# A change to a kernel

A Trainium2 kernel in raw Bass. Each change is traced through the code before it is run; then its result is given, and at the end why.

## The inputs

From the reference program:

~~~python
D_MODEL = 1024
BATCH = 1
SEQ = 256
DEPTH = 1
CHUNK = 64
SSM_INNER = 1024
SSM_HEAD_DIM = 64
SSM_HEADS = SSM_INNER // SSM_HEAD_DIM
SSM_GROUPS = 2
SSM_STATE = 128
SSM_CONV = 4
SSM_CONV_DIM = SSM_INNER + 2 * SSM_GROUPS * SSM_STATE
LRU_WIDTH = 1024
LRU_BLOCKS = 16
LRU_BLOCK = LRU_WIDTH // LRU_BLOCKS
LRU_CONV = 4
LRU_C = 8.0
FFN_DIM = 3072
FFN_CONV = 3
N_BRANCHES = 2
RMS_EPS = 1e-6
IN_SPLITS = (
    SSM_INNER,
    SSM_INNER + SSM_CONV_DIM,
    SSM_INNER + SSM_CONV_DIM + SSM_HEADS,
    SSM_INNER + SSM_CONV_DIM + SSM_HEADS + LRU_WIDTH,
    SSM_INNER + SSM_CONV_DIM + SSM_HEADS + 2 * LRU_WIDTH,
)
N_IN = SSM_INNER + SSM_CONV_DIM + SSM_HEADS + 2 * LRU_WIDTH + N_BRANCHES * D_MODEL
N_BRANCH = 4
BRANCH_W = D_MODEL // 2
DN_HEADS = 4
DN_DK = BRANCH_W // DN_HEADS
DN_DV = BRANCH_W // DN_HEADS
DN_CHUNK = 64
CONV_W = 4
GM_GROUPS = 4
GM_CH = BRANCH_W // GM_GROUPS
GM_CHUNK = 128
SW_HEADS = 8
SW_KV_HEADS = 2
SW_HD = BRANCH_W // SW_HEADS
def setup_inputs(seed=0):
    out = dict(first_inputs(seed))
    for name, value in second_inputs(seed + 1).items():
        if name != "x":
            out[name + "_2"] = value
    return out
def setup_inputs(seed=0):
    import zlib
    import numpy as np
    out = dict(_drawn_inputs(seed))
    spreads = {}
    factors = {'lru_br': 27.634,
     'lru_bi': 8.0,
     'gate_b': 7.344,
     'ffn_conv_b': 2.719,
     'norm_mem_2': 8.0,
     'gm_norm_2': 15.675,
     'sinks_2': 42.408,
     'a_log_2': 4.158,
     'dt_bias_2': 3.186,
     'dn_norm_2': 8.0,
     'spatial_b_2': 8.0}
    for name, (base, spread) in spreads.items():
        noise = np.random.default_rng([zlib.crc32(name.encode()), seed]).standard_normal(out[name].shape)
        drawn = base * np.exp(spread * noise) if base else spread * noise
        out[name] = __import__('jax').numpy.asarray(drawn.astype(out[name].dtype))
    for name, factor in factors.items():
        out[name] = (out[name] * factor).astype(out[name].dtype)
    return out
~~~

## The kernel

This version passes the check below. Parts that the changes do not touch are left out, as marked.

~~~python
from contextlib import ExitStack
import numpy as np
import concourse.bass as bass
from concourse import mybir
F = mybir.dt.float32
R = mybir.dt.float32r
BF = mybir.dt.bfloat16
I32 = mybir.dt.int32
ALU = mybir.AluOpType
ACT = mybir.ActivationFunctionType
AX = mybir.AxisListType
MUL, ADD, SUB, MAX, MIN = ALU.mult, ALU.add, ALU.subtract, ALU.max, ALU.min
P = 128
T = 256
# ... lines 15 to 44 left out
        for half in range(2):
# ... lines 46 to 75 left out
        for kind, half in STEPS[at]:
# ... lines 77 to 82 left out
        for half in range(2):
# ... lines 84 to 132 left out
    def now(self, *event):
        self.n += 1
        self.at[event] = self.n
        return self.sem, 1
    def of(self, *event):
        return self.sem, self.at.get(event, 1) if Tally.counting else self.at[event]
# ... lines 139 to 152 left out
FIRST, LAST = {}, {}
for _q, (_c, _u) in enumerate(UNITS):
    FIRST.setdefault(STREAM[_c][0], _q)
    LAST[STREAM[_c][0]] = _q
NR, NS = 5, 4
MIDDLE = [name for name, _, _ in STREAM[[s[0] for s in STREAM].index("dnq0"):[s[0] for s in STREAM].index("gt3_0_0")]]
class Walk:
    def __init__(self, split):
        self.split, self.q, self.split_to, self.t, self.lanes = split, 0, 0, 0, []
    def unit(self, ahead=NS - 1):
        q = self.q
        self.q += 1
        while self.split_to <= min(q + ahead, NU - 1):
            self.split(self.split_to)
            self.split_to += 1
        return q
# ... lines 169 to 172 left out
    def four(self, ticks):
        us = [self.unit(3 - j) for j in range(4)]
        for _ in range(ticks):
            self.tick()
        return us
    def tick(self):
        self.t += 1
        for lane in self.lanes:
            next(lane, None)
    def mid(self):
        for lane in self.lanes:
            next(lane, None)
# ... lines 185 to 187 left out
    def cols(self, name, together=False, mid=None):
        assert FIRST[name] == self.q, (name, self.q)
        n = LAST[name] - FIRST[name] + 1
        for j in range(n):
            self.unit(NS - 1 - j if together else NS - 1)
            if mid is not None and j < n - 1:
                mid()
            if not together:
                self.tick()
def pair(name):
    return {"g": name[:5], "u": name[:5], "w": name.split("_")[0], "m": "mv", "v": name[:2]}[name[0]]
def bank_table():
    bank, n = {}, 1
    for name, _, _ in STREAM:
        if name[:2] == "fd" or name == "mk3" or name[:2] in ("gt", "wo", "w2", "vu", "vv", "vz") and name[-1] == "1":
# ... lines 203 to 216 stand in the diff
            for tt in range(2):
                n = (n + 1) % 3
                bank[pair(name), tt] = n
        elif name[:2] == "wo":
            for tt in range(2):
                bank[pair(name), tt] = 3 + 2 * tt + int(name[2])
        elif name == "mk2":
            for tt in range(2):
                bank[pair(name), tt] = 1 + tt
        elif name[:3] == "w2o":
            for tt in range(2):
                bank[pair(name), tt] = {"00": 5, "01": 6, "10": 7}.get(f"{name[3]}{tt}", (n + 1) % 3)
        else:
            n = (n + 1) % 3
            bank[name] = n
    before, had = {}, {}
    for name, b in bank.items():
        before[name] = had.get(b)
        had[b] = name
    return bank, before
BANK, BEFORE = bank_table()
# ... lines 238 to 246 left out
POST_BANK = {"mixpost": [[3, 4], [5, 6]], "fpost": [[4, 5], [6, 7]],
             "post2": [[BANK[f"w2o{c}", tt] for c in range(2)] for tt in range(2)]}
TURN_BANK = {"fpre": [7, 0, 3, 4]}
# ... lines 250 to 264 left out
def build_program(nc, first, gates, ws, par, con, masks, bd, rows, swt, xin, xtok, min_, post, decay, gates2, out):
    ctx = ExitStack()
    with ctx:
        def sb(name, shape, dt=F):
            return ctx.enter_context(nc.sbuf_tensor("t_" + name, shape, dt))
# ... lines 270 to 275 left out
        PB = [ctx.enter_context(nc.psum_tensor(f"bank{i}", [P, 512], F)) for i in range(8)]
        parT, conT = sb("par", [P, NPAR]), sb("con", [P, NCON])
        bdT = sb("bd", [P, 16, P])
        X = sb("x", [P, 8, T])
# ... lines 280 to 290 left out
        ARENA = sb("arena", [P, 90 * 256])
        BR = sb("br", [P, 2, 2048], R)
        def ar(kb, *shape):
            n = 1
            for k in shape:
                n *= k
            v = ARENA[:, kb * 256:kb * 256 + n]
            if len(shape) == 2:
                return v.rearrange("p (a b) -> p a b", a=shape[0])
            if len(shape) == 3:
                return v.rearrange("p (a b c) -> p a b c", a=shape[0], b=shape[1])
            return v
        RAW = [sb(f"raw{i}", [P, 1024]) for i in range(NR)]
# ... lines 304 to 310 stand in the diff
        maskW = sb("maskW", [P, 384], BF)
        maskD = sb("maskD", [P, 128])
        identB = sb("identB", [P, 128], BF)
        INCL, SAME, INCS = cn("incl"), cn("same"), cn("incs")
        PX, PW = sb("px", [P, 1024]), sb("pw", [P, 768])
        MSK = ar(74, 384)
        XBC = ar(0, 12, T)
        XDT = ar(12, 2, 16, 64)
# ... lines 319 to 329 left out
        DEC += [X.rearrange("p k t -> p (k t)")[:, 384 * i:384 * i + 384] for i in range(4)]
# ... lines 331 to 335 left out
        DTS = WH[NS - 1][:, 0:256].rearrange("p (k c) -> p k c", k=8)
        BAW = ar(60, 8, 8)
        BAS = BR[:, 0, 0:128].rearrange("p (k c) -> p k c", k=8)
        YBh, YBl = (BR[:, i, :].rearrange("p (k t) -> p k t", k=8) for i in range(2))
        MEMF, MEMQ = ar(16, 8, T), ar(24, 8, T)
        MG = ar(36, 8, T)
        MP = ar(44, 8, T)
        XT, OT, XS = X.rearrange("p k t -> p (k t)").rearrange("p (a b) -> p a b", a=2), ar(0, 2, 1024), ar(8, 2, 1024)
        POSTW = {"mixpost": ar(76, 1024), "fpost": ar(64, 1024), "post2": ar(70, 1024)}
        MK = ar(40, 4, T)
# ... lines 346 to 351 stand in the diff
        XQ = ar(19, 4, T)
        GU, GV = ar(23, 2, 512), ar(27, 2, 512)
        XZ, SZ, DZ = ar(31, 4, T), ar(35, 4, T), ar(52, 4, T)
        ROW = ar(56, 6, T)
        KT, VB, KBE = ar(62, 2, 4, 128), ar(66, 2, 4, 128), ar(70, 2, 4, 128)
        OTK, ONT = ar(70, 2, 4, 128), ar(66, 2, 4, 128)
        ET = ar(74, 2, 4, 128)
# ... lines 359 to 386 left out
        def half(bank, j):
            return PB[bank][:, T * j:T * j + T]
        def two(bank):
            return PB[bank][:, :].rearrange("p (k t) -> p k t", k=2)
        def heads(bank):
            return PB[bank][:, :].rearrange("p (h e) -> p h e", h=4)
# ... lines 393 to 401 left out
        hi, lo, unit = tally("split_hi"), tally("split_lo"), tally("unit")
        a_xw, d_xw = tally("xw_hi"), tally("xw_lo")
        a_sq, d_add, p_norm, d_rs = tally("norm_square"), tally("norm_add"), tally("norm_sum"), tally("norm_rsqrt")
        d_f, a_hh, d_hl, g_hl = tally("normed"), tally("h_hi"), tally("h_lo"), tally("h_lo2")
        a_ev, d_ev = tally("evac_act"), tally("evac_dve")
        a_cv, d_cv, a_silu = tally("conv_first"), tally("conv_taps"), tally("conv_silu")
# ... lines 408 to 421 left out
        p_xm, a_xm, d_xm = tally("xm_pe"), tally("xm_act"), tally("xm_dve")
        p_sw, a_sw, d_sw = tally("sw_pe"), tally("sw_act"), tally("sw_dve")
        a_br, d_br, g_br = tally("branch_hi"), tally("branch_lo"), tally("branch_lo2")
        p_tok, d_acc, p_m2, a_m2 = tally("tokens_done"), tally("acc"), tally("merged2_turned"), tally("merged2_hi")
        def evacuated(name):
            if name[0] == "turn" and name[1] == "pre2":
                return d_hl.of("pre2", 0, 4 * TILE_BANK[0].index(name[2]) + 3)
# ... lines 429 to 438 stand in the diff
            return d_ev.of(name)
        def unit_done(q):
            return unit.of(q)
        def tokens_done(name, tt):
            return unit.of(LAST[name]) if tt else p_tok.of(name)
        def post_done(tag, tt, c):
            if tt == 0 or (tag, c) == ("fpost", 0):
                return p_tok.of(tag, tt, c)
            return unit.of(LAST["fd11" if tag == "fpost" else {"mixpost": "wo", "post2": "w2o"}[tag] + f"{c}_1"])
# ... lines 448 to 454 left out
        def sp_program(e):
# ... lines 456 to 459 left out
            for i in range(2):
                e.dma_start(X[:, 4 * i:4 * i + 4, :], xin[:, 4 * i:4 * i + 4, :]).then_inc(s_x[i], 16)
# ... lines 462 to 467 left out
            for q in range(NR, NU):
# ... lines 469 to 475 left out
                if q == LAST["g7"] + NS + NR + 2:
# ... lines 477 to 482 left out
                if q == FIRST["fu4"]:
                    e.wait_ge(*d_ev.of("sum", "ps3"))
# ... lines 485 to 489 left out
                if q == 26:
                    e.wait_ge(s_decay[0], 16)
                    e.wait_ge(*unit.of(LAST["xbc5"]))
# ... lines 493 to 513 left out
        def pe_program(e):
            walk = Walk(lambda q: None)
            def three(o, wh, wl, xh, xl, first, last):
                e.matmul(o, wh, xh, start=first, stop=False, skip_group_check=True)
                e.matmul(o, wh, xl, start=False, stop=False, skip_group_check=True)
                return e.matmul(o, wl, xh, start=False, stop=last, skip_group_check=True)
            def mm(o, l, r, st=True, sp=True):
                return e.matmul(o, l, r, start=st, stop=sp, skip_group_check=True)
            def tr(o, i):
                return e.transpose(o, i, ident[0:i.shape[0], 0:i.shape[0]])
            def weights(q, a):
                return [w[q % NS][:, :].rearrange("p (a b) -> p a b", a=a) for w in (WH, WL)]
            def split_ready(q):
                e.wait_ge(*lo.of(q))
            def bank_free(name):
                if BEFORE[name] is not None:
                    e.wait_ge(*evacuated(BEFORE[name]))
            def chunk(name, xh, xl, beside=()):
                b, n = BANK[name], LAST[name] - FIRST[name] + 1
                for j in range(n):
                    q = walk.unit()
                    wh, wl = weights(q, 8)
                    split_ready(q)
                    if j == 0:
                        bank_free(name)
                    for k in range(8):
                        if (j, k) in beside:
                            beside[j, k]()
                        if k == 4:
                            walk.mid()
                        m = three(half(b, j), wh[:, k, :], wl[:, k, :], xh[:, k, :], xl[:, k, :], k == 0, k == 7)
                    m.then_inc(*unit.now(q))
                    walk.tick()
            def chunk_by_units(name, xh, xl, x_ready):
                b = BANK[name]
                for j in range(2):
                    q = walk.unit(NS - 1 - j)
                    wh, wl = weights(q, 8)
                    split_ready(q)
                    if j == 0:
                        bank_free(name)
                    for k in range(8):
                        if j == 0:
# ... lines 557 to 573 stand in the diff
                wh, wl = weights(u, 2)
                for tt in tokens:
                    if first:
                        bank_free((pair(name), tt))
                    o, sl = PB[BANK[pair(name), tt]][:, :], slice(128 * tt, 128 * tt + 128)
                    for kk in range(2):
                        k = k0 + kk
                        m = swapped(o, xh[:, k, sl], xl[:, k, sl], wh[:, kk, :], wl[:, kk, :], first and kk == 0, last and kk == 1)
                    if tt == 0 and last and len(tokens) == 2:
                        m.then_inc(*p_tok.now(name))
                    if tt == 0 and len(tokens) == 2:
                        walk.mid()
                return m
            def swapped(o, xh, xl, wh, wl, first, last):
                mm(o, xh, wh, first, False)
                mm(o, xh, wl, False, False)
                return mm(o, xl, wh, False, last)
            def out_project(names, tag, xh, xl, ready, ticks):
                for n, name in enumerate(names[:2]):
                    for j in range(2):
                        u = walk.unit()
                        split_ready(u)
                        ready(j)
                        turned(name, u, 2 * j, xh, xl, j == 0, False).then_inc(*unit.now(u))
# ... lines 598 to 600 left out
                for tt in range(2):
                    for i, u in enumerate(us):
                        if tt == 0:
                            split_ready(u)
                            ready(2 + i % 2)
                        m = turned(names[2 + i // 2], u, 4 + 2 * (i % 2), xh, xl, False, i % 2 == 1, (tt,))
# ... lines 607 to 650 left out
            def norm_sums_last(tag, bank, sq):
                e.wait_ge(*a_sq.of(tag, 3))
                column_sums(bank, 0, [sq[:, 6, :], sq[:, 7, :]], False, True).then_inc(*p_norm.now(tag, "sum"))
# ... lines 654 to 656 left out
            def norm_spread(tag, bank):
                e.wait_ge(*d_rs.of(tag))
                spread(bank, 0, 0, True).then_inc(*p_norm.now(tag, "row"))
            def ssd_lane():
# ... lines 661 to 674 left out
                mm(PB[6][0:16, 192:320], adt[:, 1, :], INCL[:, :], False, True).then_inc(*p_dt.now("cols"))
                for g in range(2):
# ... lines 677 to 682 left out
                    mm(PB[4][:, T:384], B[:, 128:256], C[:, 128:256]).then_inc(*p_ssd.now("cb", g))
# ... lines 684 to 720 left out
            def lru_lane():
                for k in range(8):
                    yield from walk.until(T_LRU[k])
                    e.wait_ge(*d_cv.of(f"lx{k // 2}"))
# ... lines 725 to 730 left out
                    mm(PB[7][:, T:512], bdT[:, 8 + k, :], XC[:, k, :]).then_inc(*p_lru.now(k))
                yield
            def rows_lane():
# ... lines 734 to 741 left out
                mm(PB[6][:, 24:32], SAME[:, :], SM[:, 152:160]).then_inc(*p_rw.now("gc"))
# ... lines 743 to 748 left out
            def dn_lane():
                q_, k_, v_ = QKV[:, 0:4, :], QKV[:, 4:8, :], QKV[:, 8:12, :]
                def bank(name):
# ... lines 752 to 922 left out
            def sw_lane():
# ... lines 924 to 930 left out
                for n, (i, a_) in enumerate(SW_ORDER):
# ... lines 932 to 939 left out
                    mm(PB[6][:, 128:384], q[:, 128:256], kt, False, True).then_inc(*p_sw.now("s", i, a_))
# ... lines 941 to 948 left out
                    mm(PB[6][:, 128:T], SWV_[:, 1, :], pt[:, T:384], False, True).then_inc(*p_sw.now("o", i, a_))
# ... lines 950 to 962 left out
            def normed(tag):
                def ready(k):
                    e.wait_ge(*(g_hl if k % 2 and tag == "mix" else d_hl).of(tag, k))
                return ready
# ... lines 967 to 990 left out
            for i in range(4, 8):
                chunk(f"g{i}", Hh, Hl)
            walk.tick()
            walk.tick()
            def hidden(q):
                return lambda: e.wait_ge(*d_yb.of(q))
            for i in range(4):
                chunk(f"pl{i}", YBh, YBl, {(0, 2 * q): hidden(q) for q in range(4)} if i == 0 else ())
            e.wait_ge(*d_ya.of(6))
            e.wait_ge(*g_ya.of(7))
            chunk("ps0", Hh, Hl)
            mem_sums()
            chunk("ps1", Hh, Hl)
            norm_spread("mem", 3)
            chunk("ps2", Hh, Hl)
            chunk("ps3", Hh, Hl)
# ... lines 1007 to 1010 left out
            chunk("mk0", Hh, Hl)
            chunk("mk1", Hh, Hl, {(1, 0): turn_rows("fpre", 0), (1, 4): turn_rows("fpre", 1)})
            def down(q):
                for kk in range(2):
                    u = walk.unit()
                    j = 2 * q + kk
                    split_ready(u)
# ... lines 1018 to 1021 left out
                    walk.tick()
            def down_rows(u, j, tt):
                wh, wl = weights(u, 2)
                sl = slice(128 * tt, 128 * tt + 128)
                for c in range(2):
                    m = swapped(PB[POST_BANK["fpost"][tt][c]][:, :], Fh(j)[:, sl], Fl(j)[:, sl], wh[:, c, :], wl[:, c, :], j == 0, j == 23)
                    if j == 23 and c == 0:
                        m.then_inc(*p_tok.now("fpost", tt, 0))
                return m
            def Fh(j):
                return YBh[:, j % 8, :]
            def Fl(j):
# ... lines 1034 to 1042 stand in the diff
            for tt, i in ((0, 0), (0, 1), (1, 0), (0, 2), (0, 3), (1, 1), (1, 2), (1, 3)):
                if tt == 0:
                    split_ready(us[i])
                    e.wait_ge(*(d_fp.of("low") if i == 3 else g_fl.of(20 + i)))
                m = down_rows(us[i], 20 + i, tt)
                if tt == 1:
                    m.then_inc(*unit.now(us[i]))
                elif i == 3:
                    m.then_inc(*p_tok.now("fpost", 0, 1))
            for i in range(2):
                for j in range(2):
                    u = walk.unit()
                    split_ready(u)
# ... lines 1056 to 1058 left out
                    for tt in range(2):
                        m = turned(f"mk{2 + i}", u, 4 * i + 2 * j, Hh, Hl, i == 0 and j == 0, i == 1 and j == 1, (tt,))
# ... lines 1061 to 1063 left out
                    if i == 1:
                        walk.tick()
            turn_tile(1)
            us = walk.four(0)
            for tt in range(2):
                for i, u in enumerate(us):
                    if tt == 0:
                        split_ready(u)
                    e.wait_ge(*d_hl.of("pre2", tt, 2 * i + 1))
                    m = turned(f"vu{i // 2}", u, 2 * i, Hh, Hl, i == 0, i == 3, (tt,))
# ... lines 1074 to 1079 left out
            for k in range(8):
                mm(PB[6][0:16, 0:T], BAS[:, k, :], Hh[:, k, :], k == 0, False)
                m = mm(PB[6][0:8, 0:T], BAS[:, k, 0:8], Hl[:, k, :], False, k == 7)
            m.then_inc(*p_rw.now("ba"))
            for i in range(6):
                chunk(f"dnq{i}", Hh, Hl)
            def rows_of_tokens(name):
                for i in range(2):
                    for j in range(2):
                        u = walk.unit()
                        split_ready(u)
                        turned(f"{name}{i}", u, 4 * i + 2 * j, Hh, Hl, i == 0 and j == 0, i == 1 and j == 1).then_inc(*unit.now(u))
# ... lines 1092 to 1124 left out
        def act_program(e):
            def split(q):
                e.wait_ge(s_raw[q % NR], 16 * (q // NR + 1))
                if q >= NS:
                    e.wait_ge(*unit_done(q - NS))
                e.activation(WH[q % NS][:, :], RAW[q % NR][:, :], ACT.Copy, bias=0.0, scale=1.0).then_inc(*hi.now(q))
# ... lines 1131 to 1133 left out
            def chunk_done(name):
                e.wait_ge(*unit.of(LAST[name]))
            def conv_first(name, tiles, w, nt, taps, bias):
                for src, o, i in tiles:
                    if bias is None:
                        m = act(o, src, ACT.Copy, scale=pc(w, (taps - 1) * nt + i))
                    else:
                        m = act(o, src, ACT.Identity, scale=pc(w, (taps - 1) * nt + i), bias=pc(bias, i))
                m.then_inc(*a_cv.now(name))
            def h_parts(tag, f):
                for k in range(8):
                    e.wait_ge(*d_f.of(tag, k))
                    act(Hh[:, k, :], f[:, k, :], ACT.Copy).then_inc(*a_hh.now(tag, k))
# ... lines 1147 to 1198 left out
            def token_norm(post, pre, q, between):
# ... lines 1200 to 1220 left out
                for k in range(8):
                    if k == kept:
                        chunk_done(last)
                    act(Hh[:, k, :], half(TURN_BANK[pre][k // 2], k % 2), ACT.Copy, scale=pc(pre, k)).then_inc(*a_hh.now(pre, k))
            def conv_lane():
                for i, t in T_SILU.items():
                    yield from walk.until(t)
                    e.wait_ge(*d_cv.of(f"xbc{i}"))
                    x2 = XBC[:, 2 * i:2 * i + 2, :]
                    act(x2, x2, ACT.Silu).then_inc(*a_silu.now(i))
                for j in range(24):
                    yield from walk.until(T_FU[j] + 1)
                    cg = FC[:, 2 * (j % 2), :]
                    e.wait_ge(*d_cv.of(f"fu{j}", 2, 0))
# ... lines 1235 to 1237 left out
                    if j >= 8:
                        e.wait_ge(*unit.of(LAST[f"fd{(j - 8) // 2}"]))
# ... lines 1240 to 1244 left out
                for i in range(6):
                    yield from walk.until(151 + 2 * i)
                    e.wait_ge(*d_cv.of(f"dnq{i}"))
                    qk = QKV[:, 2 * i:2 * i + 2, :]
                    act(qk, qk, ACT.Silu).then_inc(*a_silu.now(f"dnq{i}"))
                yield
            def mem_evac(name, o, i):
                chunk_done(name)
                act(o[:, 2 * i:2 * i + 2, :], two(BANK[name]), ACT.Copy).then_inc(*a_ev.now(name))
# ... lines 1254 to 1386 left out
            def gm_xm_lane():
# ... lines 1388 to 1402 left out
                for gp in range(2):
                    yield from walk.until(196 + 2 * gp)
                    e.wait_ge(*p_gm.of("t", gp))
                    act(BRB[1][0][:, 2 * gp:2 * gp + 2, :], two(7), ACT.Copy).then_inc(*a_br.now(1, gp))
# ... lines 1407 to 1423 left out
            for k in range(8):
                if k % 4 == 0:
                    e.wait_ge(s_x[k // 4], 16)
                act(YBh[:, k, :], X[:, k, :], ACT.Copy, scale=WMIX[:, k:k + 1]).then_inc(*a_xw.now(k))
            split(0)
            for i in range(4):
                act(SC0[:, 2 * i:2 * i + 2, :], X[:, 2 * i:2 * i + 2, :], ACT.Square).then_inc(*a_sq.now("mix", i))
# ... lines 1431 to 1457 left out
            def xbc_first(i):
                name = f"xbc{i}"
                if i >= 4:
                    e.wait_ge(*d_ev.of(name))
# ... lines 1462 to 1472 left out
            for i in range(4):
# ... lines 1474 to 1477 left out
                chunk_done(name)
                conv_first(name, [(half(BANK[name], j), XC[:, 2 * i + j, :], 2 * i + j) for j in range(2)], "lcw", 8, 4, "lcb")
                walk.cols(f"z{i}")
                chunk_done(f"z{i}")
                act(ZS[:, 2 * i:2 * i + 2, :], two(BANK[f"z{i}"]), ACT.Tanh, scale=0.5).then_inc(*a_ev.now("tanh", f"z{i}"))
            for i in range(4):
                walk.cols(f"ly{i}")
                chunk_done(f"ly{i}")
                act(LY[:, 2 * i:2 * i + 2, :], two(BANK[f"ly{i}"]), ACT.Copy).then_inc(*a_ev.now(f"ly{i}"))
            for i in range(4, 8):
                gates(i)
            walk.tick()
            walk.tick()
            for i in range(4):
                walk.cols(f"pl{i}")
                if i == 2:
                    for k in range(8):
                        e.wait_ge(*d_ssd.of("ya", k))
                        act(Hh[:, k, :], XBC[:, k, :], ACT.Copy).then_inc(*a_ya.now(k))
# ... lines 1497 to 1500 left out
            for i in range(4):
                walk.cols(f"ps{i}")
                e.wait_ge(*d_ev.of("sum", f"ps{i}"))
# ... lines 1504 to 1507 left out
            for q in range(4):
                sl = slice(2 * q, 2 * q + 2)
                e.wait_ge(*d_mem.of(2 * q + 1))
                if q == 0:
                    chunk_done("ps3")
                act(Hh[:, sl, :], MEMF[:, sl, :], ACT.Copy).then_inc(*a_mh.now(1, q))
            sqrt_table()
            token_norm("mixpost", "fpre", FIRST["mk0"], lambda: mem_evac("mk0", MK, 0))
            walk.cols("mk0")
            walk.cols("mk1")
            mem_evac("mk1", MK, 1)
# ... lines 1519 to 1529 stand in the diff
            chunk_done("fu23")
            for q in range(4):
                sl = slice(2 * q, 2 * q + 2)
                act(Hh[:, sl, :], MEMF[:, sl, :], ACT.Copy).then_inc(*a_mh.now(2, q))
            e.wait_ge(s_ba, 16)
            second_norm(FIRST["mk2"])
            walk.cols("mk2", True)
            walk.cols("mk3")
            for tt in range(2):
                e.wait_ge(*tokens_done("mk3", tt))
                act(MV[:, tt, :], PB[BANK["mv", tt]][:, :], ACT.Copy).then_inc(*a_ev.now("free", "mv", tt))
            walk.four(0)
            for tk in range(2):
                e.wait_ge(*tokens_done("vu1", tk))
                act(GU[:, tk, :], PB[BANK["vu", tk]][:, :], ACT.Gelu_apprx_tanh).then_inc(*a_ev.now("free", "vu", tk))
                walk.ahead(FIRST["dnq0"] + 2)
            for i in range(6):
                name = f"dnq{i}"
                walk.cols(name)
                chunk_done(name)
                conv_first(name, [(half(BANK[name], j), QKV[:, 2 * i + j, :], 2 * i + j) for j in range(2)], "cw2", 12, 4, None)
            def plain(name, n, dst, f):
                for i in range(n):
                    walk.cols(f"{name}{i}")
                    chunk_done(f"{name}{i}")
                    act(dst[:, 2 * i:2 * i + 2, :], two(BANK[f"{name}{i}"]), f).then_inc(*a_ev.now(f"{name}{i}"))
            def half_tanh(name, dst):
                for i in range(2):
                    walk.cols(f"{name}{i}")
                    chunk_done(f"{name}{i}")
                    act(dst[:, 2 * i:2 * i + 2, :], two(BANK[f"{name}{i}"]), ACT.Tanh, scale=0.5).then_inc(*a_ev.now("tanh", f"{name}{i}"))
            def rows_of_tokens(name, dst, f, event, scale=1.0):
                walk.cols(f"{name}0")
                walk.unit()
                walk.tick()
                walk.unit()
                for tk in range(2):
# ... lines 1567 to 1569 left out
                    act(dst[:, tk, :], PB[BANK[name, tk]][:, :], f, scale=scale).then_inc(*a_ev.now(event, name, tk))
                walk.tick()
# ... lines 1572 to 1579 left out
            act(SWVt[:, 0, :], half(BANK["swkv"], 1), ACT.Copy).then_inc(*a_ev.now("swkv"))
# ... lines 1581 to 1600 left out
            def split_merged(hf, q):
                sl = slice(4 * hf + 2 * q, 4 * hf + 2 * q + 2)
                e.wait_ge(*p_m2.of(hf, q))
                act(Hh[:, sl, :], two(3 + q), ACT.Copy, scale=0.5).then_inc(*a_m2.now(hf, q))
            for at, n in enumerate(ORDER):
                for kind, hf in STEPS[at]:
# ... lines 1607 to 1621 left out
                    for tt in range(2):
# ... lines 1623 to 1629 left out
                        act(GTH[hf][:, tt, :], PB[BANK[name[:5], tt]][:, :], ACT.Tanh, scale=0.5).then_inc(*a_ev.now("free", name[:5], tt))
# ... lines 1631 to 1641 left out
        def dve_program(e):
            def split(q):
                e.wait_ge(*hi.of(q))
                e.tensor_tensor(WL[q % NS][:, :], RAW[q % NR][:, :], WH[q % NS][:, :].bitcast(F), SUB).then_inc(*lo.now(q))
# ... lines 1646 to 1655 left out
            def chunk_done(name):
                e.wait_ge(*unit.of(LAST[name]))
            def taps(name, tiles, w, nt, n):
                for s in range(1, n):
                    for j, (src, o, i) in enumerate(tiles):
                        if s > 1:
                            e.wait_ge(*d_cv.of(name, s - 1, j))
                        elif j == 0:
                            e.wait_ge(*a_cv.of(name))
                        m = stt(o[:, s:T], src[:, 0:T - s], pc(w, (n - 1 - s) * nt + i), o[:, s:T], MUL, ADD)
                        m.then_inc(*(d_cv.now(name) if s == n - 1 and j == len(tiles) - 1 else d_cv.now(name, s, j)))
# ... lines 1667 to 1672 left out
            def rsqrt(tag, rows3, bank, n, total, summed):
                e.wait_ge(*summed)
                ts(rows3[:, 1, 0:n], PB[bank][:, 0:n], 1.0 / total, MUL, EPS, ADD).then_inc(*d_rs.now(tag, "v"))
                newton(tag, rows3, n)
            def newton(tag, rows3, n):
# ... lines 1678 to 1683 left out
                ts(v, v, -0.5, MUL).then_inc(*d_rs.now(tag, "half"))
# ... lines 1685 to 1705 left out
            def h_parts(tag, f, x, w, bank, between):
                e.wait_ge(*p_norm.of(tag, "row"))
                for k in range(9):
                    if k in between:
                        walk.ahead(between[k])
                    if k < 8:
                        stt(f[:, k, :], x[:, k, :], w[:, k:k + 1], PB[bank][:, 0:T], MUL, MUL).then_inc(*d_f.now(tag, k))
                    if k % 2:
                        q = k - 1
                        e.wait_ge(*a_hh.of(tag, q))
                        tt(Hl[:, q, :], f[:, q, :], Hh[:, q, :].bitcast(F), SUB).then_inc(*d_hl.now(tag, q))
# ... lines 1717 to 1720 left out
            def row_rsqrt(tag, kind, tt):
# ... lines 1722 to 1724 left out
                ts(h, s[:, 1:2], b, ADD, -0.5, MUL).then_inc(*d_ns.now(tag, tt, "half"))
# ... lines 1726 to 1745 left out
            def tile_lows(tt, ks):
                for k in ks:
                    e.wait_ge(*a_hh.of("pre2", tt, min(k | 3, 5) if tt == 0 and k < 6 else k | 3))
                    cols = slice(128 * tt, 128 * tt + 128)
                    stt(Hl[:, k, cols], PB[TILE_BANK[tt][k // 4]][:, 128 * (k % 4):128 * (k % 4) + 128], pc("pre2", k),
                        Hh[:, k, cols].bitcast(F), MUL, SUB).then_inc(*d_hl.now("pre2", tt, k))
# ... lines 1752 to 1781 left out
            def token_norm(post, pre, q):
# ... lines 1783 to 1801 left out
                for k in range(8):
                    e.wait_ge(*a_hh.of(pre, k | 1))
                    stt(Hl[:, k, :], half(TURN_BANK[pre][k // 2], k % 2), pc(pre, k), Hh[:, k, :].bitcast(F), MUL, SUB).then_inc(*d_hl.now(pre, k))
# ... lines 1805 to 1830 left out
            def ffn_lane():
                for j in range(24):
                    yield from walk.until(T_FU[j] + 1)
                    e.wait_ge(*a_fg.of(j))
                    e.wait_ge(*d_cv.of(f"fu{j}"))
                    if j >= 2:
                        e.wait_ge(*g_fl.of(j - 2))
                    tt(FF[:, j % 2, :], FC[:, 2 * (j % 2), :], FC[:, 2 * (j % 2) + 1, :], MUL).then_inc(*d_fp.now(j))
# ... lines 1839 to 1842 left out
            def ssd_lane():
# ... lines 1844 to 1898 left out
                for t in range(4):
# ... lines 1900 to 1902 left out
                    e.wait_ge(*d_ev.of(f"z{t}"))
# ... lines 1904 to 2075 left out
            def dn_out_lane():
# ... lines 2077 to 2086 left out
                for i in range(2):
# ... lines 2088 to 2090 left out
                    e.wait_ge(*d_ev.of("dnz1"))
                    stt(QKV[:, sl, :], two(dn_bank(f"ot{i}")), HDNN, DZ[:, sl, :], MUL, MUL).then_inc(*d_dn.now("y", i))
# ... lines 2093 to 2098 left out
            def gm_xm_lane():
# ... lines 2100 to 2119 left out
                for h in range(4):
# ... lines 2121 to 2134 left out
                    e.wait_ge(*d_ev.of("xmz1"))
                    stt(XQ[:, h, :], XZ[:, h, :], 0.5, PB[7][:, 0:T], MUL, MUL).then_inc(*d_xm.now("y", h))
                for gp in range(2):
# ... lines 2138 to 2140 left out
                    tt(yl, two(7), yh.bitcast(F), SUB).then_inc(*d_br.now(1, "low", gp))
                yield
            def sw_lane():
# ... lines 2144 to 2148 left out
                for n, (i_, a_) in enumerate(SW_ORDER):
# ... lines 2150 to 2166 left out
                    e.wait_ge(*d_ev.of("swz1"))
# ... lines 2168 to 2174 left out
            for k in range(8):
                e.wait_ge(*a_xw.of(k))
                stt(YBl[:, k, :], X[:, k, :], WMIX[:, k:k + 1], YBh[:, k, :].bitcast(F), MUL, SUB).then_inc(*d_xw.now(k))
# ... lines 2178 to 2195 left out
            ts(h, v, -0.5, MUL).then_inc(*d_rs.now("mix", "half"))
# ... lines 2197 to 2217 left out
            def xbc_taps(i):
                name = f"xbc{i}"
                src = [half(BANK[name], j) for j in range(2)]
                if i >= 4:
                    tmp = RAWX[i - 4]
                    chunk_done(name)
                    tt(tmp, two(BANK[name]), ROWR.unsqueeze(1).to_broadcast([P, 2, T]), MUL).then_inc(*d_ev.now(name))
# ... lines 2225 to 2232 left out
            for i in range(4):
# ... lines 2234 to 2241 left out
                stt(z2, z2, 1.0, two(BANK[f"z{i}"]), ADD, MUL).then_inc(*d_ev.now(f"z{i}"))
# ... lines 2243 to 2246 left out
            walk.tick()
            walk.tick()
            for i in range(4):
                walk.cols(f"pl{i}")
                if i == 2:
                    for k in range(0, 8, 2):
                        e.wait_ge(*a_ya.of(k))
                        tt(Hl[:, k, :], XBC[:, k, :], Hh[:, k, :].bitcast(F), SUB).then_inc(*d_ya.now(k))
                chunk_done(f"pl{i}")
                e.wait_ge(*a_ev.of(f"g{4 + i}"))
                stt(MP[:, 2 * i:2 * i + 2, :], GG[:, 8 + 2 * i:10 + 2 * i, :], 1.0, two(BANK[f"pl{i}"]), ADD, MUL).then_inc(*d_ev.now(f"pl{i}"))
            def merge(i):
                name, o = f"ps{i}", MG[:, 2 * i:2 * i + 2, :]
                walk.cols(name)
                chunk_done(name)
                stt(o, GG[:, 2 * i:2 * i + 2, :], 1.0, two(BANK[name]), ADD, MUL).then_inc(*d_ev.now(name))
                e.wait_ge(*d_ev.of(name))
                tt(o, o, MP[:, 2 * i:2 * i + 2, :], ADD).then_inc(*d_ev.now("sum", name))
# ... lines 2265 to 2280 left out
            walk.cols("wo0_0", True)
            walk.cols("wo1_0", True)
            walk.four(4)
            e.wait_ge(s_xt, 16)
            token_norm("mixpost", "fpre", FIRST["mk0"])
            walk.cols("mk0")
            walk.cols("mk1")
# ... lines 2288 to 2295 stand in the diff
            second_norm(FIRST["mk2"])
            walk.cols("mk2", True)
            walk.cols("mk3")
            walk.four(0)
            for i in range(6):
                name = f"dnq{i}"
                walk.cols(name)
                taps(name, [(half(BANK[name], j), QKV[:, 2 * i + j, :], 2 * i + j) for j in range(2)], "cw2", 12, 4)
            ts(NSINK, pc("sinks", 0, 8), -1.0, MUL)
            def gated(name, dst):
                e.wait_ge(*a_ev.of("tanh", name))
                stt(dst, dst, 1.0, two(BANK[name]), ADD, MUL).then_inc(*d_ev.now(name))
            for name in MIDDLE[6:]:
# ... lines 2309 to 2313 left out
                elif name == "vz1":
                    for tk in range(2):
                        e.wait_ge(*a_ev.of("tanh", "vz", tk))
                        stt(GV[:, tk, :], GV[:, tk, :], 1.0, PB[BANK["vz", tk]][:, :], ADD, MUL).then_inc(*d_ev.now("free", "vz", tk))
                    e.wait_ge(*d_gm.of("y", 1))
                    for tk in range(2):
                        e.wait_ge(*d_ev.of("free", "vz", tk))
                        stt(GU[:, tk, :], GU[:, tk, :], 0.5, GV[:, tk, :], MUL, MUL).then_inc(*d_gm.now("z", tk))
            def split_merged(hf, q):
                sl = slice(4 * hf + 2 * q, 4 * hf + 2 * q + 2)
                e.wait_ge(*a_m2.of(hf, q))
                stt(Hl[:, sl, :], two(3 + q), 0.5, Hh[:, sl, :].bitcast(F), MUL, SUB).then_inc(*d_acc.now("lo", hf, q))
# ... lines 2326 to 2367 left out
        def pool_program(e):
# ... lines 2369 to 2371 left out
            def h_low(tag, f):
                for k in range(1, 8, 2):
                    e.wait_ge(*a_hh.of(tag, k))
                    tt(Hl[:, k, :], f[:, k, :], Hh[:, k, :].bitcast(F), SUB).then_inc(*g_hl.now(tag, k))
            def mem_low(use, behind):
                e.wait_ge(*lo.of(behind))
                for q in range(4):
                    sl = slice(2 * q, 2 * q + 2)
                    e.wait_ge(*a_mh.of(use, q))
                    tt(Hl[:, sl, :], MEMF[:, sl, :], Hh[:, sl, :].bitcast(F), SUB).then_inc(*g_mh.now(use, q))
# ... lines 2382 to 2440 left out
            for i in range(4):
                walk.cols(f"pl{i}")
                if i == 2:
                    for k in range(1, 8, 2):
                        e.wait_ge(*a_ya.of(k))
                        tt(Hl[:, k, :], XBC[:, k, :], Hh[:, k, :].bitcast(F), SUB).then_inc(*g_ya.now(k))
# ... lines 2447 to 2566 left out
~~~

## The check

Each version is built for the chip and then run in the instruction-level simulator with its race detector on. The run must end, and the outputs must be finite and agree with the reference within bounds. A version can fail by a data race, a semaphore race, a deadlock, NaN or inf, wrong values, a read of memory that it has not written, or a refusal by the build. The simulator fills memory that was never written with NaN and refuses most reads of bytes that still belong to an earlier tile.

## Change 1, to the kernel above

~~~diff
--- before.py
+++ after.py
@@ -203,14 +203,15 @@
             continue
         if name in ("mk0", "mk2"):
             before_turn = {"mk0": "fpre", "mk2": "pre2"}[name]
-            for b in (0, 3):
+            for b in (0, 3, 7) if name == "mk0" else (0, 3):
                 bank["turn", before_turn, b] = b
         if name[:3] == "xbc" and name != "xbc4":
             bank[name] = {"0": 7, "1": 5, "2": 7, "3": 5, "5": 5}[name[3]]
         elif name in ("mk0", "mk1"):
             bank[name] = 1 + int(name[2])
         elif name[:2] == "fu":
-            bank[name] = (int(name[2:]) + 1) % 4
+            for i in range(2):
+                bank[name, i] = 7 if (name, i) == ("fu0", 1) else ((1, 3), (2, 0))[int(name[2:]) % 2][i]
         elif name[:2] == "vu":
             bank[pair(name), 0], bank[pair(name), 1], n = 6, 7, 0
         elif name[:2] in ("gt", "up", "vv", "vz"):
@@ -304,7 +305,8 @@
         WH = [sb(f"wh{i}", [P, 1024], R) for i in range(NS)]
         WL = [sb(f"wl{i}", [P, 1024], R) for i in range(NS)]
         s_raw = [sem(f"s_raw{i}") for i in range(NR)]
-        Hh, Hl = sb("hh", [P, 8, T], R), sb("hl", [P, 8, T], R)
+        HX = sb("hx", [P, 2, 8, T], R)
+        Hh, Hl = HX[:, 0, :, :], HX[:, 1, :, :]
         SM = sb("sm", [P, 394])
         NW = SM[:, 304:352].rearrange("p (a b) -> p a b", a=3)
         NW2 = SM[:, 352:364].rearrange("p (a b) -> p a b", a=3)
@@ -346,6 +348,7 @@
         MV = ar(48, 2, 512)
         FC = ar(52, 2 * 2, T)
         FF = ar(56, 2, T)
+        FSUM = ar(32, 4, T)
         QKV = ar(0, 12, T)
         SWQt, SWK2 = ar(12, 4, T), ar(58, 2, T)
         SWVt, SWV_ = ar(17, 1, T), ar(18, 2, 128)
@@ -429,10 +432,12 @@
             if name[0] == "turn":
                 return d_hl.of(name[1], 2 * TURN_BANK[name[1]].index(name[2]) + 1)
             if isinstance(name, tuple):
+                if name[0][:2] == "fu":
+                    return d_ev.of(name[0])
                 if name[0][:2] == "wo":
                     return d_ns.of("weighted", "mixpost", name[1], int(name[0][2]))
                 return (d_ev if name[0] == "vz" else a_ev if name[0][:2] in ("gt", "mv", "vu", "vv") else d_acc).of("free", *name)
-            if name[:2] in ("fu", "lx") or name[:3] in ("xbc", "dnq") and name not in ("xbc4", "xbc5"):
+            if name[:2] == "lx" or name[:3] in ("xbc", "dnq") and name not in ("xbc4", "xbc5"):
                 return d_cv.of(name)
             if name[:2] in ("ly", "mk") or name[:3] in ("xmq", "swq") or name == "swkv" or name[0] == "g" and name[1:].isdigit():
                 return a_ev.of(name)
@@ -557,17 +562,32 @@
                             x_ready(k)
                         m = three(half(b, j), wh[:, k, :], wl[:, k, :], xh[:, k, :], xl[:, k, :], k == 0, k == 7)
                     m.then_inc(*unit.now(q))
-            def chunk_by_k(name, xh, xl, x_ready):
-                b = BANK[name]
-                qs = [walk.unit(NS - 1 - j) for j in range(LAST[name] - FIRST[name] + 1)]
+            def apart(b, wh, wl, k):
+                mm(two(b), wh[:, k, :], HX[:, :, k, :], k == 0, False)
+                return mm(half(b, 1), wl[:, k, :], Hh[:, k, :], False, k == 7)
+            def chunk_apart(name):
+                for j in range(2):
+                    q = walk.unit()
+                    wh, wl = weights(q, 8)
+                    split_ready(q)
+                    bank_free((name, j))
+                    for k in range(8):
+                        if k == 4:
+                            walk.mid()
+                        m = apart(BANK[name, j], wh, wl, k)
+                    m.then_inc(*unit.now(q))
+                    walk.tick()
+            def chunk_by_k(name, x_ready):
+                qs = [walk.unit(NS - 1 - j) for j in range(2)]
                 for q in qs:
                     split_ready(q)
-                bank_free(name)
                 for k in range(8):
                     x_ready(k)
                     for j, q in enumerate(qs):
+                        if k == 0:
+                            bank_free((name, j))
                         wh, wl = weights(q, 8)
-                        m = three(half(b, j), wh[:, k, :], wl[:, k, :], xh[:, k, :], xl[:, k, :], k == 0 and j == 0, k == 7)
+                        m = apart(BANK[name, j], wh, wl, k)
                         if k == 7:
                             m.then_inc(*unit.now(q))
             def turned(name, u, k0, xh, xl, first, last, tokens=(0, 1)):
@@ -1034,9 +1054,9 @@
                 return YBl[:, j % 8, :]
             for j in range(24):
                 if j == 0:
-                    chunk_by_k("fu0", Hh, Hl, normed("fpre"))
+                    chunk_by_k("fu0", normed("fpre"))
                 else:
-                    chunk(f"fu{j}", Hh, Hl)
+                    chunk_apart(f"fu{j}")
                 if j % 2 == 1 and 3 <= j < 23:
                     down((j - 3) // 2)
             us = walk.four(3)
@@ -1519,11 +1539,11 @@
             for j in range(24):
                 name = f"fu{j}"
                 walk.cols(name, j == 0)
-                chunk_done(name)
+                e.wait_ge(*d_ev.of(name))
                 if j >= 2:
                     e.wait_ge(*d_fp.of(j - 2))
-                b, c = BANK[name], 2 * (j % 2)
-                conv_first(name, [(half(b, 0), FC[:, c, :], j), (half(b, 1), FC[:, c + 1, :], 24 + j)], "fcw", 48, 3, "fcb")
+                c = 2 * (j % 2)
+                conv_first(name, [(FSUM[:, c + i, :], FC[:, c + i, :], 24 * i + j) for i in range(2)], "fcw", 48, 3, "fcb")
                 if j % 2 == 1 and 3 <= j < 23:
                     walk.cols(f"fd{(j - 3) // 2}")
             walk.four(3)
@@ -2288,8 +2308,12 @@
             for j in range(24):
                 name = f"fu{j}"
                 walk.cols(name, j == 0)
-                b, c = BANK[name], 2 * (j % 2)
-                taps(name, [(half(b, 0), FC[:, c, :], j), (half(b, 1), FC[:, c + 1, :], 24 + j)], "fcw", 48, 3)
+                c = 2 * (j % 2)
+                for i in range(2):
+                    e.wait_ge(*unit.of(FIRST[name] + i))
+                    m = e.tensor_reduce(FSUM[:, c + i, :], two(BANK[name, i]).rearrange("p w t -> p t w"), AX.X, ADD)
+                m.then_inc(*d_ev.now(name))
+                taps(name, [(FSUM[:, c + i, :], FC[:, c + i, :], 24 * i + j) for i in range(2)], "fcw", 48, 3)
                 if j % 2 == 1 and 3 <= j < 23:
                     walk.cols(f"fd{(j - 3) // 2}")
             walk.four(3)
~~~

### Trace

1. The diff in order.
- `bank_table`: adds `("turn","fpre",7)` and gives each `fu` two keys `(name, i)`. `fu0` gets banks 1 and 7, later even `fu` 1 and 3, odd `fu` 2 and 0.
- `HX` `[P,2,8,T]` replaces two tensors; `Hh`, `Hl` become its slices.
- `FSUM = ar(32,4,T)`, new arena buffer.
- `evacuated`: tuple `fu` keys go to `d_ev.of(name[0])`; `fu` leaves the `d_cv` line.
- PE: `apart`, `chunk_apart`, and a rewritten `chunk_by_k`; both call sites change.
- ACT: waits `d_ev.of(name)` instead of `chunk_done`; `conv_first` reads `FSUM`.
- DVE: two `tensor_reduce` per `fu` into `FSUM`, `d_ev.now(name)`, then taps from `FSUM`.

2. Bank table by hand. The loop appends turn entries for banks 0, 3, 7, then `mk0`:1, `mk1`:2, then `fu0`:(1,7), `fu1`:(2,0), `fu2`:(1,3), `fu3`:(2,0), up to `fu22`:(1,3), `fu23`:(2,0). BEFORE gives `("fu0",0)` ← `mk0`, `("fu0",1)` ← turn 7, `("fu1",0)` ← `mk1`, `("fu1",1)` ← turn 0, `("fu2",0)` ← `("fu0",0)`, `("fu2",1)` ← turn 3, `("fu3",·)` ← `fu1`. At the end, turn pre2 bank 0 follows `("fu23",1)`, bank 3 follows `("fu22",1)`, and `mv` banks 1 and 2 follow `("fu22",0)` and `("fu23",0)`. All are tuples that the new branch resolves to `d_ev.of("fu..")`; the "turn" test comes first and does not catch them.

3. Is bank 7 free when `fu0` unit 1 starts? `TURN_BANK["fpre"]` is `[7,0,3,4]`, so index 0 gives `d_hl.of("fpre", 1)`. The DVE op for k=1 waits `a_hh.of(pre, 1)` and is the last reader of bank 7; ACT's reads are behind that `a_hh`. The wait sits under `if k == 0`, before the clearing matmul. DVE needs nothing from `fu0` to reach k=1, so no cycle. Banks 0 and 3 likewise wait `d_hl` 3 and 5.

4. Does bank 7 clash with the `fd` rows? `POST_BANK["fpost"]` is `[[4,5],[6,7]]`, so `down(0)`, issued at j=3, starts a group in bank 7. The body of `down` is partly left out. Earlier on the same PE queue, `fu2` waits `bank_free(("fu2",0))`, which is `d_ev.of("fu0")`, carried by the reduce of bank 7. PE cannot reach `down(0)` with that read unfinished.

5. Arithmetic of `apart`. The first matmul moves `HX[:, :, k, :]`, `[128,2,256]`, 512 columns, within the 512 limit and exactly one 2 KiB bank. It puts wh·xh into half 0 and wh·xl into half 1. The second adds wl·xh to half 1. At k=0 only the wide matmul has start, clearing the bank and setting bits on all 512 columns; the half-bank matmul has start False and so adds. By the Trainium skill's page on PSUM, a start matmul clears the bits of the whole bank, so a start on the second would have hurt; it has none. Each bank now has one group, so the old condition `j == 0` is rightly gone. Half 0 plus half 1 equals the former three products.

6. The reduce. `two(bank)` is `[128,2,256]`; rearranged to `[128,256,2]` and summed over the last axis, it gives `[128,256]`, the shape of `FSUM[:, c+i, :]`. One PSUM input, fp32 SBUF output, on VectorE: legal, and no low-precision output. The partition stays in dim 0. The order of positional arguments `AX.X, ADD` cannot be confirmed from the printed lines; the Trainium skill does not say.

7. Does the reduce start only after the bank is complete? It waits `unit.of(FIRST[name] + i)`. In `chunk_apart`, unit j increments on its k=7 matmul. In `chunk_by_k`, both increments come at k=7 on the last matmul of each bank. While DVE reads bank 1, PE may write bank 7 or 3, a different bank. `fu2` enters bank 1 after `d_ev` of `fu0`, incremented by the later of two reduces on a FIFO engine. For j=23, reads of 2 and 0 are followed by `mv` and the turn under their table waits.

8. `FSUM` hazards. ACT reads slots c, c+1 after `d_ev(j)`. DVE taps read them after `a_cv.of(name)`, which ACT reaches only past `d_ev(j)`, so the same-engine read after write is closed by semaphores through ACT. The next write to those slots is at j+2: ACT's reads for j ended before `a_cv(j)`, for which DVE waited in taps j; DVE's own reads in taps j are closed by the wait for `a_cv(j+1)` in the taps on `fu j+1`, which ACT reaches only past `d_ev(j+1)`, incremented by a DVE reduce after taps j.

9. Who else owns arena KiB 32 to 36? `MEMQ` is 24 to 32, `MG` starts at 36, `MK` is 40 to 44, `MV` 48 to 52, `FC` 52 to 56, `FF` 56 to 58, `OT` and `XS` 0 to 16, `MEMF` 16 to 24, `POSTW["fpost"]` 64 to 68. `XZ` at 31 to 35 and `SZ` at 35 are written in the second block, after the `fu` loop. Some earlier arena views are left out; the visible ones of this phase avoid the range.

10. Could the new ACT wait deadlock? ACT issues all splits of `cols(fu j)` first, then waits `d_ev(j)`. DVE, after its own `cols(fu j)`, needs those `hi` values and `unit` of `fu j`. PE needs `lo`, already issued by DVE, and `d_ev(j-2)`. Lanes inside DVE's `cols` wait for `a_fg` of an earlier j, whose `d_cv` DVE already issued. No backward edge appears.

11. Constants and ticks. Column `24*i + j` reproduces `j` and `24 + j`. `chunk_apart` has one mid and one tick per unit, as `chunk` does. `d_ev` is incremented on DVE only. `HX` takes 16 KiB per partition, the same as two 8 KiB tensors, and `Hh[:, k, :]` and `.bitcast(F)` act on the slices.

12. Weighing: no fault is found in order, values or banks. The riskiest new access is `fu0` unit 1 in bank 7, closed before by `d_hl.of("fpre", 1)` and after by `bank_free(("fu2",0))`. What remains is the unprinted owners of KiB 32 to 36 and the reduce's argument order. The forecast is a pass.

Verdict before the run: it passes the check (chance of passing: 83 in 100).

### Result

The version passed the check. It also gave the right result on a Trainium2 chip.

## Why change 1 passed

A near version failed with a data race:

~~~text
PsumBankConflict: PSUM bank conflict (core 0): PE WRITE(bank7) and the earlier DVE READ(bank7) both use PSUM bank 7, partitions 0-31, and nothing orders them: the earlier instruction is DVE instruction #428 and engine PE is only synchronized with DVE instructions through #427.
[cut]
~~~

From that version to this one:

~~~diff
--- before.py
+++ after.py
@@ -204,5 +204,5 @@
         if name in ("mk0", "mk2"):
             before_turn = {"mk0": "fpre", "mk2": "pre2"}[name]
-            for b in (0, 3):
+            for b in (0, 3, 7) if name == "mk0" else (0, 3):
                 bank["turn", before_turn, b] = b
         if name[:3] == "xbc" and name != "xbc4":
~~~

The riskiest place is bank 7, which `fu0` unit 1 now takes. The turn for `fpre` puts its first pair there (`TURN_BANK = {"fpre": [7, 0, 3, 4]}`), and DVE reads the bank at k=0 and k=1 in the `stt(Hl[:, k, :], half(TURN_BANK[pre][k // 2], k % 2), ...)` loop.

The added 7 in `for b in (0, 3, 7) if name == "mk0" else (0, 3)` makes `("turn", "fpre", 7)` the predecessor of `("fu0", 1)`. So `bank_free((name, j))` waits `d_hl.of("fpre", 1)`, set by the last of those reads.

The near version lacks the 7. From the printed table the predecessor is then likely `xbc2`, long since evacuated. Of the other waits before that write (`split_ready` and the first bank's `bank_free` among them), the one on the turn's reads, `x_ready(0)`, is only `d_hl.of("fpre", 0)`. That fits the message: PE synchronized through DVE #427 (likely k=0), while nothing orders #428 (likely k=1), which reads bank 7, before the PE write.

The message applies the rule that two engines' accesses to one PSUM bank must be ordered; the Trainium skill's PSUM page has the same hazard per bank and quadrant. The passing version was also right on a chip; no chip run of the near version is shown.

The trace in hindsight. Step 3 decided it: it asked whether bank 7 is free and closed it with `d_hl.of("fpre", 1)`, the wait the near version loses; step 2 had derived the table entry behind it. Step 6 left the order `AX.X, ADD` open, and the build and run settle it. Step 9 rested on left-out arena views; the pass shows no harm from `FSUM` at 32 to 36 KiB in this run. Step 4 relied on a partly unprinted `down`, but its wait at `fu2` is printed.

To carry over. When a PSUM bank table drives the waits and a new user is given a bank, check that the bank's actual last reader is in the table, and that the resulting wait names the last read of that bank and not an earlier one.
